# A change to a kernel

A Trainium2 kernel in raw Bass. Each change is traced through the code before it is run; then its result is given, and at the end why.

## The inputs

From the reference program:

~~~python
D_MODEL = 1024
BATCH = 1
SEQ = 512
DEPTH = 2
CHUNK = 64
N_A_LAYERS = DEPTH // 2
N_B_LAYERS = DEPTH - N_A_LAYERS
EPS = 1e-6
RET_HEADS = 4
RET_DK = D_MODEL // RET_HEADS
RET_DV = 2 * RET_DK
RET_QK = RET_HEADS * RET_DK
RET_V = RET_HEADS * RET_DV
RET_IN = 2 * RET_QK + 2 * RET_V
ROPE_BASE = 10000.0
DIFF_HEAD_DIM = 64
DIFF_HEADS = D_MODEL // (2 * DIFF_HEAD_DIM)
DIFF_QK = DIFF_HEADS * 2 * DIFF_HEAD_DIM
DIFF_V = DIFF_HEADS * 2 * DIFF_HEAD_DIM
Q_BLOCK = 128
N_GROUPS = 4
EXPERTS_PER_GROUP = 4
N_EXPERTS = N_GROUPS * EXPERTS_PER_GROUP
TOP_K_IN_GROUP = 2
EXPERT_HIDDEN = D_MODEL
ROUTE_BLOCK = 128
kernel_name = 'yoco_retention_diffattn_hmoe_adaln'
_drawn_inputs = setup_inputs
def setup_inputs(seed: int = 0) -> dict:
    key = jax.random.key(seed)
    ks = jax.random.split(key, 32)
    f32 = jnp.float32
    D = D_MODEL
    def nrm(k, shape, fan_in):
        return jax.random.normal(k, shape, f32) * (fan_in ** -0.5)
    def gain(k, shape):
        return 1.0 + 0.02 * jax.random.normal(k, shape, f32)
    def small(k, shape):
        return 0.01 * jax.random.normal(k, shape, f32)
    return {
        'x': jax.random.normal(ks[0], (BATCH, SEQ, D), f32),
        'c': jax.random.normal(ks[1], (BATCH, D), f32),
        'ada_w': nrm(ks[2], (DEPTH, D, 6 * D), D),
        'ada_b': small(ks[3], (DEPTH, 6 * D)),
        'norm_mix': gain(ks[4], (DEPTH, D)),
        'norm_ffn': gain(ks[5], (DEPTH, D)),
        'ret_w_in': nrm(ks[6], (N_A_LAYERS, D, RET_IN), D),
        'ret_gn': gain(ks[7], (N_A_LAYERS, RET_V)),
        'ret_w_out': nrm(ks[8], (N_A_LAYERS, RET_V, D), RET_V),
        'kv_ada_w': nrm(ks[9], (D, 2 * D), D),
        'kv_ada_b': small(ks[10], (2 * D,)),
        'kv_norm': gain(ks[11], (D,)),
        'kv_w': nrm(ks[12], (D, DIFF_QK + DIFF_V), D),
        'k_norm': gain(ks[13], (DIFF_HEAD_DIM,)),
        'diff_w_q': nrm(ks[14], (N_B_LAYERS, D, DIFF_QK), D),
        'q_norm': gain(ks[15], (N_B_LAYERS, DIFF_HEAD_DIM)),
        'diff_lam': 0.1 * jax.random.normal(ks[16], (N_B_LAYERS, 4, DIFF_HEAD_DIM), f32),
        'diff_subln': gain(ks[17], (N_B_LAYERS, 2 * DIFF_HEAD_DIM)),
        'diff_w_out': nrm(ks[18], (N_B_LAYERS, DIFF_V, D), DIFF_V),
        'moe_w_group': nrm(ks[19], (DEPTH, D, N_GROUPS), D),
        'moe_b_group': small(ks[20], (DEPTH, N_GROUPS)),
        'moe_w_expert': nrm(ks[21], (DEPTH, D, N_EXPERTS), D),
        'moe_b_expert': small(ks[22], (DEPTH, N_EXPERTS)),
        'moe_w1': nrm(ks[23], (DEPTH, N_EXPERTS, D, EXPERT_HIDDEN), D),
        'moe_w3': nrm(ks[24], (DEPTH, N_EXPERTS, D, EXPERT_HIDDEN), D),
        'moe_w2': nrm(ks[25], (DEPTH, N_EXPERTS, EXPERT_HIDDEN, D), EXPERT_HIDDEN),
    }
def setup_inputs(seed=0):
    import zlib
    import numpy as np
    out = dict(_drawn_inputs(seed))
    spreads = {}
    factors = {'kv_ada_b': 3.821,
     'kv_norm': 6.432,
     'k_norm': 6.265,
     'q_norm': 8.0,
     'diff_lam': 2.876,
     'diff_subln': 4.726,
     'moe_b_group': 3.62,
     'moe_b_expert': 3.964}
    for name, (base, spread) in spreads.items():
        noise = np.random.default_rng([zlib.crc32(name.encode()), seed]).standard_normal(out[name].shape)
        drawn = base * np.exp(spread * noise) if base else spread * noise
        out[name] = jnp.asarray(drawn.astype(out[name].dtype))
    for name, factor in factors.items():
        out[name] = (out[name] * factor).astype(out[name].dtype)
    return out
~~~

## The kernel

This version passes the check below. Parts that the changes do not touch are left out, as marked.

~~~python
import math
from contextlib import ExitStack
import numpy as np
import concourse.bass as bass
from concourse import mybir
from concourse.alu_op_type import AluOpType as ALU
F32 = mybir.dt.float32
F32R = mybir.dt.float32r
I32 = mybir.dt.int32
ACT = mybir.ActivationFunctionType
AX = mybir.AxisListType
ds = bass.ds
P = 128
T = 512
D = 1024
TT = T // P
KD = D // P
EPS = 1e-6
RH, RK, RV = 4, 256, 512
AHEADS, HD = 8, 64
LAMBDA_INIT = 0.8 - 0.6 * math.exp(-0.3)
CHUNK = 64
NG, EPG = 4, 4
NE = NG * EPG
# ... lines 25 to 28 left out
RING = 4
PRE_CHUNKS = 8
HEAD_CHUNKS, HEAD_SPLIT = 20, 8
MOE_CHUNKS = 12
MIX_CHUNKS = 16
HALVES = 28
HEAD_ORDER = [0, "a", "a", 1, "a", "a", 2, "a", "a", 3, "a", "a", 4, "a", "a", 5, "a", "a", 6, 7]
KV_SLOT = [0, 1, 2, 0, 1, 2, 0, 1]
# ... lines 37 to 52 left out
def build_trunk(nc, io, out, stop=None):
    ctx = ExitStack()
    def sb(name, shape, dt=F32):
        return ctx.enter_context(nc.sbuf_tensor(name, shape, dt))
    def sem(name):
        return ctx.enter_context(nc.semaphore(name))
    with ctx:
        AH = sb("act_hi", [P, KD, T], F32R)
        AL = sb("act_lo", [P, KD, T], F32R)
        BH = sb("act2_hi", [P, 2048], F32R)
# ... lines 63 to 65 left out
        PT = sb("pick", [P, TT, P], F32R)
        RAW = sb("w_raw", [P, RING, 2048])
        X = sb("x_res", [P, TT, D])
        TAB = sb("table", [P, 3 * P])
        ONES = sb("ones", [P, 2])
# ... lines 71 to 73 left out
        ident, tri, iota = TAB[:, 0:P], TAB[:, P:2 * P], TAB[:, 2 * P:3 * P]
# ... lines 75 to 80 left out
        sdv, lam_s = so, cT[:, 0:4]
        def sc(at, n):
            return SC[:, at:at + n]
# ... lines 84 to 94 left out
        AUX = ctx.enter_context(nc.psum_tensor("aux", [P, 4, 512], F32))
# ... lines 96 to 113 left out
        n_sd, n_rows, n_T, n_hi, n_lo = (sem(x) for x in ("n_sd", "n_rows", "n_T", "n_hi", "n_lo"))
# ... lines 115 to 117 left out
        acc_free = sem("acc_free")
# ... lines 119 to 122 left out
        x_done = sem("x_done")
        out_done = sem("out_done")
        ht_out, lg_ps, lg_exp, lg_in = sem("ht_out"), sem("lg_ps"), sem("lg_exp"), sem("lg_in")
        cnt_ready, rank_ps = sem("cnt_ready"), sem("rank_ps")
        routed, over_set, pick_ready, picked = sem("routed"), sem("over_set"), sem("pick_ready"), sem("picked")
# ... lines 128 to 136 left out
        a_sq, a_ss, a_sd, a_kn, a_T, a_kv = (sem(x) for x in ("a_sq", "a_ss", "a_sd", "a_kn", "a_T", "a_kv"))
        ks_in, s_ps, s_max, s_exp, s_a, s_aT, s_at = (sem(x) for x in ("ks_in", "s_ps", "s_max", "s_exp", "s_a", "s_aT", "s_at"))
        s_o, s_out, s_on, s_oT, s_ohi, s_olo = (sem(x) for x in ("s_o", "s_out", "s_on", "s_oT", "s_ohi", "s_olo"))
        lam_in, lam_sum, lam_exp, lam_ready = sem("lam_in"), sem("lam_sum"), sem("lam_exp"), sem("lam_ready")
        s_root = sem("s_root")
        out_free = sem("out_free")
        own = {e: sem(f"own_{e}") for e in ("act", "dve", "pool")}
        def hold(pool, s, value):
            pool.wait_ge(s, value)
            pool.sem_inc(pool_held, 1)
        class Own:
            def __init__(self, eng, name):
                self.eng, self.sem, self.base, self.n = eng, own[name], 0, 0
                self.pool = name == "pool"
            def step(self, ins):
                self.n += 1
                ins.then_inc(self.sem, 1)
                self.eng.wait_ge(self.sem, self.base + self.n)
                if self.pool:
                    self.eng.sem_inc(pool_held, 1)
# ... lines 157 to 163 left out
        C_HEAD = PRE_CHUNKS
        C_MOE0 = C_HEAD + RH * HEAD_CHUNKS
# ... lines 166 to 168 left out
        def moe_s(layer, n0):
            return S_MOE0 if layer == 0 else n0 * MOE_CHUNKS + (S_MOE0 + MIX_CHUNKS)
        def moe_arrived(layer, n0, slot):
            at = C_MOE0 // RING
            return at if layer == 0 else n0 * (MOE_CHUNKS // RING) + (at + [7, 5, 4, 0][slot])
        def load_chunk(eng, slot, src, kt, used):
            if used is not None:
                eng.wait_ge(raw_used, used)
                eng.sem_inc(sp_held, 1)
            eng.dma_start(RAW[:, slot, :].rearrange("p (k n) -> p k n", k=kt), src).then_inc(raw_arrived[slot], 16)
        def split_hi(eng, rslot, wslot, arrived, steps):
            eng.wait_ge(raw_arrived[rslot], 16 * arrived)
            if steps is not None:
                eng.wait_ge(pe_steps, steps)
            eng.activation(WH[:, wslot, :], RAW[:, rslot, :], ACT.Copy).then_inc(hi_done, 1)
        def split_lo(eng, rslot, wslot, arrived, steps, hi):
            eng.wait_ge(raw_arrived[rslot], 16 * arrived)
            if steps is not None:
                eng.wait_ge(pe_steps, steps)
            eng.wait_ge(hi_done, hi)
            eng.tensor_tensor(WL[:, wslot, :], RAW[:, rslot, :], WH[:, wslot, :].bitcast(F32),
                              ALU.subtract).then_inc(raw_used, 1)
        def mm3(out_ap, ah, al, wh, wl, first, last):
            nc.tensor.matmul(out_ap, ah, wh, start=first, stop=False)
            nc.tensor.matmul(out_ap, ah, wl, start=False, stop=False)
            return nc.tensor.matmul(out_ap, al, wh, start=False, stop=last)
        def norm_views(n):
            if n in (0, 1, 4):
# ... lines 197 to 204 stand in the diff
        rows2 = ada_rows.rearrange("(v h) n -> v (h n)", h=2)
        X_DONE = {1: 32, 2: 36, 3: 36, 4: 52, 5: 56}
        SD_BASE = {0: 0, 1: 4, 2: 8, 4: 12}
        def norm_pool(pool, n):
            v = norm_views(n)
            pool.dma_start(v["B"], rows2[NORM_ROWS[n]:NORM_ROWS[n] + 1, :].broadcast_to([P, D])).then_inc(mod_in, 16)
# ... lines 211 to 218 stand in the diff
                    act.wait_ge(x_done, X_DONE[n] - TT + t + 1)
                o.step(act.activation(v["J"], X[:, t, :], ACT.Square, accum_out=ss[:, t:t + 1]))
                act.activation(sdv[:, t:t + 1], ss[:, t:t + 1], ACT.Sqrt, bias=eps, scale=1.0 / D).then_inc(n_sd, 1)
        def norm_dve_rows(dve, n, t, o):
            v = norm_views(n)
            if t == 0:
                dve.wait_ge(mod_in, 48 * (n + 1))
                o.step(dve.scalar_tensor_tensor(v["S"], v["S"], 1.0, v["G"], ALU.add, ALU.mult))
            if n != 3:
                dve.wait_ge(n_sd, SD_BASE[n] + t + 1)
                o.step(dve.reciprocal(rstd[:, t:t + 1], sdv[:, t:t + 1]))
            hr = v["HR"][:, (t % 2) * D:(t % 2 + 1) * D]
            if t >= 2:
                dve.wait_ge(n_T, TT * n + t - 1)
            o.step(dve.scalar_tensor_tensor(hr, X[:, t, :], rstd[:, t:t + 1], v["S"], ALU.mult, ALU.mult))
            dve.tensor_tensor(hr, hr, v["B"], ALU.add).then_inc(n_rows, 1)
        def norm_pe(pe, n, t):
            hr = norm_views(n)["HR"][:, (t % 2) * D:(t % 2 + 1) * D]
            pe.wait_ge(n_rows, TT * n + t + 1)
            if t >= 2:
                if n in (1, 4):
                    pe.wait_ge(ht_out, TT * (n == 4) + t - 1)
                else:
                    pe.wait_ge(n_lo, TT * n + t - 1)
            for k in range(KD):
                q = 2 * (t % 2) + k // 4
                last = nc.tensor.transpose(AUX[:, q, (k % 4) * P:(k % 4 + 1) * P], hr[:, k * P:(k + 1) * P], ident)
# ... lines 246 to 253 stand in the diff
            dve.wait_ge(n_hi, TT * n + t + 1)
            dve.tensor_tensor(AL[:, :, t * P:(t + 1) * P], aux_pair(t), AH[:, :, t * P:(t + 1) * P].bitcast(F32),
                              ALU.subtract).then_inc(n_lo, 1)
        def norm_dve(dve, n, o):
            for t in range(TT):
                norm_dve_rows(dve, n, t, o)
                if t:
                    norm_dve_lo(dve, n, t - 1)
            norm_dve_lo(dve, n, TT - 1)
        def ada_acc(dve, o, q, buf, slots, arrived):
            for m in range(2):
# ... lines 265 to 274 left out
                dve.sem_inc(raw_used, 1)
            dve.sem_inc(ada_ready, 1)
        def ada_sum(pe, q, buf):
            pe.wait_ge(ada_ready, q + 1)
            pe.wait_ge(row_ready, q)
            nc.tensor.matmul(AUX[0:1, 3, :], ONES[:, 0:1], ACC1[buf], start=True, stop=True).then_inc(ada_ps, 1)
        def ada_row(dve, q):
            dve.wait_ge(ada_ps, q + 1)
            dve.wait_ge(bias_in, (q + 1) * 16)
            dve.tensor_tensor(ROW, AUX[0:1, 3, :], ROW, ALU.add).then_inc(row_ready, 1)
# ... lines 285 to 302 left out
        def free_steps(S):
            return S * 4 + 4
        def fin(S, t=3):
# ... lines 306 to 317 stand in the diff
                    else:
                        o, ks, n = ACC[:, t, :], range(4), 512
                    for k in ks:
                        kt = k if halves == 2 else 4 * q + k
                        last = mm3(o, ah(kt, t), al(kt, t), WH[:, slot, k * n:(k + 1) * n], WL[:, slot, k * n:(k + 1) * n],
                                   first=(k == 0 and (q == 0 or halves == 2)),
                                   last=(k == ks[-1] and (q == 1 or halves == 2)))
                    last.then_inc(pe_steps, 1)
                    if between:
                        between(q, t)
        def out_project(pe, S0, C0, w, q, ready):
            pe.wait_ge(raw_used, C0 + 5)
            for t in range(TT):
                if ready:
                    ready(t)
                pe.wait_ge(acc_free, w * 4 + (t + 1))
# ... lines 334 to 338 left out
        def hT(A):
            return lambda kt, t: A[:, kt, t * P:(t + 1) * P]
# ... lines 341 to 346 left out
        def expert_load(sp, layer, c0, b, expert, first):
            for m in range(MOE_CHUNKS):
                src = io[W_NAME[m // 4]][layer:layer + 1, ds(expert, 1), (m % 4) * 256:(m % 4 + 1) * 256, :]
# ... lines 350 to 355 stand in the diff
                pe.wait_ge(pick_ready, g + 1)
            for t in range(TT):
                for part, rows in enumerate((rows_hi, rows_lo)):
# ... lines 359 to 367 left out
        def expert_pe(pe, layer, c0, s0, b, B):
            g = B + layer
            def mms(m, x_hi, x_lo, bank):
                pe.wait_ge(raw_used, b * MOE_CHUNKS + c0 + (m + 5))
                for k in range(2):
                    kt = 2 * (m % 4) + k
                    for n in range(2):
                        at = k * 1024 + n * 512
                        last = mm3(ACC[:, bank + n, :], x_hi[:, kt * P:(kt + 1) * P], x_lo[:, kt * P:(kt + 1) * P],
                                   WH[:, m % RING, at:at + 512], WL[:, m % RING, at:at + 512],
                                   first=(kt == 0), last=(kt == KD - 1))
# ... lines 379 to 383 left out
            if not isinstance(B, int):
                pe.wait_ge(y_half_a, B)
                pe.wait_ge(y_half_v, B)
# ... lines 387 to 389 left out
            pe.wait_ge(hid_done, B + 1)
# ... lines 391 to 395 left out
            pe.wait_ge(hid_hi, B + 1)
            pe.wait_ge(hid_lo, B + 1)
# ... lines 398 to 413 left out
        def token_rows(act, g):
            act.wait_ge(picked, g + 1)
            act.activation(XR, AUX[:, 0:2, :].rearrange("p a n -> p (a n)"), ACT.Copy).then_inc(xr_done, 1)
        def tokens_hi(act, g):
            act.wait_ge(xt_T, g + 1)
            act.activation(XTH, AUX[:, 2:4, :].rearrange("p a n -> p (a n)"), ACT.Copy).then_inc(xt_hi, 1)
        def tokens_lo(dve, g):
# ... lines 421 to 435 stand in the diff
            for m in range(7, 11):
                hi(m)
            act.wait_ge(hid_T, B + 1)
            act.activation(HTH, up_pair, ACT.Copy).then_inc(hid_hi, 1)
            token_rows(act, B + (layer + 1))
            hi(11)
            tokens_hi(act, B + (layer + 1))
        def expert_dve(dve, layer, n0, c0, s0, b, B, first):
# ... lines 444 to 454 stand in the diff
            dve.tensor_tensor(HID, up_pair, SIL, ALU.mult).then_inc(hid_done, 1)
            lo(10)
            dve.wait_ge(hid_hi, B + 1)
# ... lines 458 to 470 left out
        EL, EA, O1, O2, CN, DS1 = (small(64, 16) for _ in range(6))
        CS = [small(24), small(24)]
        WTS, DEST, DD = small(8, 4), small(8, 4), small(8, 4)
        OVX, OVE = small(8 * 16, 16), small(8)
        BR = small(20)
# ... lines 476 to 482 stand in the diff
            return v.rearrange("p (o n) -> p o n", o=1).broadcast_to([parts, a, v.shape[1]])
# ... lines 484 to 496 stand in the diff
                hr = norm_views(n)["HR"][:, (t % 2) * D:(t % 2 + 1) * D]
                o.step(dve.tensor_tensor(rows_lo[:, t, :], hr, rows_hi[:, t, :].bitcast(F32), ALU.subtract))
                dve.sem_inc(n_lo, 1)
# ... lines 500 to 518 left out
            logits(TT - 1)
        def route_dve(dve, layer, o):
            st = o.step
# ... lines 522 to 527 stand in the diff
            st(dve.tensor_tensor(LG, ACC[:, 3, 0:80].rearrange("p (t n) -> p t n", n=20), row(BR, TT), ALU.add))
            gl, el = LG[:, :, 0:NG], LG[:, :, NG:20]
            st(dve.tensor_reduce(GM, gl, AX.X, ALU.max))
# ... lines 531 to 551 left out
            dve.sem_inc(cnt_ready, 1)
            dve.wait_ge(lg_exp, layer + 1)
            st(dve.tensor_reduce(GS, EXR[:, 0:16].rearrange("p (a b) -> p a b", b=4), AX.X, ALU.add))
            st(dve.tensor_scalar(WB, EXR[:, 16:20], 1.0, None, ALU.add))
            st(dve.tensor_tensor(GT, GS, WB, ALU.mult))
# ... lines 557 to 563 stand in the diff
            st(dve.tensor_copy(CS[0][:, 8:24], OB))
            for i, s in enumerate((1, 2, 4, 8)):
# ... lines 566 to 571 left out
            it = iota[0:1, 0:MAX_OVER].rearrange("p (a o) -> p a o", o=1).broadcast_to([1, MAX_OVER, NE])
            st(dve.tensor_tensor(ov, row(oend[0:1, :], MAX_OVER, 1), it, ALU.is_le))
            st(dve.tensor_reduce(OVE[0:1, 0:MAX_OVER], ov, AX.X, ALU.add))
# ... lines 575 to 581 stand in the diff
            st(dve.tensor_tensor(EA, EA, row(ADJ, TT), ALU.mult))
            st(dve.tensor_tensor(DS1, rank, row(E128, TT), ALU.add))
            st(dve.tensor_tensor(DS1, DS1, EA, ALU.add))
# ... lines 585 to 588 left out
            dve.sem_inc(routed, 1)
        def route_act(act, layer):
            act.wait_ge(cnt_ready, layer + 1)
# ... lines 592 to 610 stand in the diff
                st(pool.tensor_tensor(PT[:, t, :], PICKA, PICKB[:, t * P:(t + 1) * P], ALU.add))
            st(pool.tensor_scalar(DD.rearrange("p a b -> p (a b)"), DD.rearrange("p a b -> p (a b)"),
                                  -float(P), None, ALU.add))
            pool.sem_inc(pick_ready, 1)
        PICK_STEPS = 13
        def blocks(eng, layer, n0, body, own_steps=None):
            base = 0 if layer == 0 else n0
# ... lines 618 to 634 left out
        def combine_pool(pool, layer, N):
            hold(pool, y_store, N * 16 + 16 * RH)
            for t in range(TT):
                s = t % 2
                if t >= 2 or layer:
                    hold(pool, x_done, X_DONE[2 if layer == 0 else 5] - TT + t - 1)
                for k in range(2):
                    pool.indirect_dma_start(
# ... lines 643 to 654 stand in the diff
                s = t % 2
                y1, y2 = sc(D * s, D), sc(2048 + D * s, D)
                dve.wait_ge(back_in[s], 32 * (2 * layer + t // 2 + 1))
                dve.wait_ge(back_act, TT * layer + t + 1)
# ... lines 659 to 664 stand in the diff
        KS = [sc(10240, 512), sc(10752, 512)]
        JUNK = PT[:, 0, :]
        OUT = RAW[:, 1, :].rearrange("p (t j v) -> p t j v", t=TT, v=P)
# ... lines 668 to 673 left out
        def qk_norm_act(act, z, w, S, gain, dst, x_wait):
            def sq(t):
                act.wait_ge(pe_steps, fin(S, t))
                if x_wait is not None:
                    act.wait_ge(x_done, x_wait)
# ... lines 679 to 685 left out
            def out_T(t):
                act.wait_ge(a_T, z * 4 + (t + 1))
                act.activation(dst(t), AUX[:, t % 2, :].rearrange("p (h c) -> p h c", c=P), ACT.Copy,
                               scale=gain).then_inc(a_kv, 1)
# ... lines 690 to 697 left out
        def qk_norm_dve(dve, z, o):
            def ab(t):
                return st8a[:, 8 * (t % 2):8 * (t % 2) + 8], st8b[:, 8 * (t % 2):8 * (t % 2) + 8]
            def sums(t):
                dve.wait_ge(a_sq, z * 4 + (t + 1))
                dve.tensor_reduce(ab(t)[0], SQ[:, t % 2, :].rearrange("p (g d) -> p g d", d=HD), AX.X, ALU.add).then_inc(a_ss, 1)
            sums(0)
            for t in range(TT):
                if t + 1 < TT:
                    sums(t + 1)
                dve.wait_ge(a_sd, z * 4 + (t + 1))
                b = ab(t)[1]
                o.step(dve.reciprocal(b, b))
                if t >= 2:
                    dve.wait_ge(a_T, z * 4 + (t - 1))
                dve.tensor_tensor(KN[:, t % 2, :].rearrange("p (g d) -> p g d", d=HD),
                                  ACC[:, t, :].rearrange("p (g d) -> p g d", d=HD),
                                  col(b, HD), ALU.mult).then_inc(acc_free, 1)
        QK_STEPS = TT
        def qk_norm_pe(pe, z, w):
            for t in range(TT):
                pe.wait_ge(acc_free, w * 4 + (4 + t + 1))
                if t >= 2:
                    pe.wait_ge(a_kv, z * 4 + (t - 1))
# ... lines 722 to 736 left out
        def head_y_lo(dve, h, t):
            dve.wait_ge(y_hi, h * 4 + (t + 1))
            dve.tensor_tensor(bview(BL)[:, :, t * P:(t + 1) * P], AUX[:, t % 2, :].rearrange("p (k c) -> p k c", c=P),
                              bview(BH)[:, :, t * P:(t + 1) * P].bitcast(F32), ALU.subtract).then_inc(y_lo, 1)
        def bview(b):
            return b[:, :].rearrange("p (k t) -> p k t", t=T)
        def residual_add(dve, o, steps, q, t, gate, tmp):
# ... lines 744 to 746 left out
            dve.sem_inc(acc_free, 1)
            dve.tensor_tensor(X[:, t, cols], X[:, t, cols], tmp[:, t % 2, :], ALU.add).then_inc(x_done, 1)
        block = ctx.enter_context(nc.Block())
        @block.sync
        def _(sp):
            sp.dma_start(X[:, :, :], io["x"].rearrange("b (t p) d -> p (b t) d", p=P)).then_inc(x_in, 16)
            sp.wait_ge(started, 1)
# ... lines 754 to 772 left out
            def experts(layer, n0):
                c0 = moe_c(layer, n0)
                base = 0 if layer == 0 else n0
# ... lines 776 to 778 left out
                sp.wait_ge(over_set, layer + 1)
# ... lines 780 to 788 left out
            c0 = moe_c(1, n0) - MIX_CHUNKS
# ... lines 790 to 793 left out
            with sp.Fori(0, 2) as g:
                for i in range(4):
# ... lines 796 to 799 left out
                    if i == 2:
                        sp.wait_ge(out_free, g + 1)
                        sp.sem_inc(sp_held, 1)
# ... lines 803 to 810 stand in the diff
            o = Own(pool, "pool")
            pool.dma_start(cT, io["c"].rearrange("b (k p) -> p (b k)", p=P), allow_slow_non_contiguous=True).then_inc(c_in, 16)
# ... lines 813 to 824 left out
            pool.memset(PICKA, 0.0).then_inc(zero_set, 1)
            hold(pool, zero_set, 1)
            with pool.Fori(0, RH) as h:
                pool.dma_start(y_rows[ds(h * 2 * P + NE * P, 2 * P), :].rearrange("(p r) (k c) -> p (r k) c", p=P, c=P),
                               PICKA.rearrange("p (o c) -> p o c", o=1).broadcast_to([P, 16, P])).then_inc(y_store, 16)
# ... lines 830 to 845 left out
            def moe_prelude(n, gate_row):
# ... lines 847 to 851 left out
                pool.dma_start(BR[:, NG:20], io["moe_b_expert"][layer:layer + 1, :].broadcast_to([P, NE])).then_inc(lg_in, 16)
                hold(pool, x_done, X_DONE[n])
                pool.dma_start(GATE, rows2[gate_row:gate_row + 1, :].broadcast_to([P, D])).then_inc(gate_in, 16)
# ... lines 855 to 861 stand in the diff
                        y_out_pool(pool, layer, b - 1, B - 1)
                n, N = blocks(pool, layer, n0, body, (o, PICK_STEPS))
                y_out_pool(pool, layer, n - 1, N - 1)
# ... lines 865 to 871 left out
            if stop == 2:
                hold(pool, x_done, 36)
                for t in range(TT):
                    pool.dma_start(out[0, t * P:(t + 1) * P, :], X[:, t, :]).then_inc(out_done, 16)
# ... lines 876 to 884 stand in the diff
                for j in range(4):
                    if j >= 2:
                        hold(pool, s_ps, g * 16 + 4 * (j - 1))
# ... lines 888 to 904 left out
        def _(act):
# ... lines 906 to 911 left out
            with act.Fori(0, RH) as h:
                def hi(i):
                    _, slot, arrived = head_pos(h, AT_SPLIT[i])
                    split_hi(act, slot, i % RING, arrived, free_steps(h * HEAD_SPLIT + i))
# ... lines 916 to 923 left out
                for t in range(TT):
                    act.wait_ge(pe_steps, fin(h * HEAD_SPLIT + 3, t))
                    act.activation(V1[:, t, :], ACC[:, t, :], ACT.Copy).then_inc(acc_free, 1)
# ... lines 927 to 940 left out
                head_y_hi(act, h, TT - 1)
                o.leave(RH)
# ... lines 943 to 949 stand in the diff
                tokens_hi(act, base + layer)
# ... lines 951 to 965 stand in the diff
                for q in range(2):
                    m = 2 * u + q
                    split_hi(act, KV_SLOT[m], m % RING, a0[0] + (m // 3 + 1), free_steps(s0 + m))
                if u < 2:
                    qk_norm_act(act, u, u, s0 + 2 * u + 1, kn_g, lambda t, u=u: KT[:, 4 * u:4 * u + 4, t * P:(t + 1) * P], None)
                else:
# ... lines 972 to 977 stand in the diff
                    slot, arrived = mix_pos(g, i)
                    split_hi(act, slot, i % RING, arrived + a0[0], free_steps(g * 4 + s0 + (8 + i)))
# ... lines 980 to 993 left out
                def copy_T(u):
                    p, vis = u % 2, (UNITS[u][1] + 1) * P
                    act.wait_ge(s_aT, g * 16 + (u + 1))
                    act.activation(EE[:, p, 1, 0:vis], AUX[:, p, 0:vis], ACT.Copy).then_inc(s_at, 1)
                def take_out(u):
# ... lines 999 to 1003 left out
                    act.sem_inc(s_out, 1)
# ... lines 1005 to 1021 left out
        def _(pe):
# ... lines 1023 to 1028 left out
            pe.wait_ge(n_lo, TT)
            with pe.Fori(0, RH) as h:
                S = h * HEAD_SPLIT
# ... lines 1032 to 1074 left out
                pe.wait_ge(acc_free, h * 20 + 12)
# ... lines 1076 to 1093 left out
            def moe(layer, n0):
                moe_norm_pe(pe, 1 if layer == 0 else 4)
                route_pe(pe, layer)
                base = 0 if layer == 0 else n0
                pe.wait_ge(over_set, layer + 1)
                pe.wait_ge(routed, layer + 1)
                pe.wait_ge(n_lo, TT * (2 if layer == 0 else 5))
                pick_tokens(pe, base + layer, 0)
                pick_tokens(pe, base + layer, 1)
                transpose_tokens(pe, base + layer)
                c0, s0 = moe_c(layer, n0), moe_s(layer, n0)
                return blocks(pe, layer, n0, lambda b, B, first: expert_pe(pe, layer, c0, s0, b, B))[1]
# ... lines 1106 to 1117 stand in the diff
                norm_pe(pe, 3, t)
            pe.wait_ge(n_lo, TT * 4)
            with pe.Fori(0, 2) as g:
# ... lines 1121 to 1124 left out
                pe.wait_ge(a_kv, g * 4 + 12)
                pe.wait_ge(acc_free, w * 4 + 8)
                def scores(u):
# ... lines 1128 to 1133 left out
                    for t in range(2):
                        rows = slice(t * HD, (t + 1) * HD)
# ... lines 1136 to 1156 left out
                def o_T(t):
                    pe.wait_ge(s_on, g * 4 + (t + 1))
                    if t >= 2:
                        pe.wait_ge(s_olo, g * 4 + (t - 1))
# ... lines 1161 to 1172 left out
                for q in range(2):
                    out_project(pe, 2 + q, g * 4 + c0 + (10 + q), w + (1 + q), q,
                                (lambda t: pe.wait_ge(s_olo, g * 4 + (t + 1))) if q == 0 else None)
# ... lines 1176 to 1179 left out
        def _(dve):
# ... lines 1181 to 1183 left out
            dve.memset(credit, 0.0).then_inc(raw_used, RING)
# ... lines 1185 to 1196 left out
            with dve.Fori(0, RH) as h:
                o.enter(h, HEAD_STEPS)
                def lo(i):
                    _, slot, arrived = head_pos(h, AT_SPLIT[i])
                    split_lo(dve, slot, i % RING, arrived, free_steps(h * HEAD_SPLIT + i), h * HEAD_SPLIT + (i + 1))
# ... lines 1202 to 1212 left out
                for t in range(TT):
# ... lines 1214 to 1222 left out
                    dve.sem_inc(acc_free, 1)
# ... lines 1224 to 1229 left out
                    dve.sem_inc(rot_done, 1)
# ... lines 1231 to 1237 left out
                for m in range(TT):
                    dve.wait_ge(st_ps, h * 4 + (m + 1))
                    n = T - m * P
                    dve.tensor_tensor(ST[:, ST_AT[m]:ST_AT[m] + n], AUX[:, m % 3, 0:n], DEC[:, 0:n], ALU.mult).then_inc(st_done, 1)
# ... lines 1242 to 1254 left out
                for t in range(TT):
                    dve.wait_ge(silu_done, h * 4 + (t + 1))
                    dve.tensor_tensor(V1[:, t, :], V1[:, t, :], SG[:, t % 2, :], ALU.mult).then_inc(y_done, 1)
                    dve.sem_inc(acc_free, 1)
# ... lines 1259 to 1268 left out
                o.leave(RH)
            if stop == 1:
# ... lines 1271 to 1277 stand in the diff
                n, N = blocks(dve, layer, n0, lambda b, B, first: expert_dve(dve, layer, n0, c0, s0, b, B, first))
                y_out_dve(dve, n * MOE_CHUNKS + s0 - 1, N - 1)
                combine_dve(dve, layer, o, gate_count)
                return N
# ... lines 1282 to 1287 stand in the diff
                                         ALU.mult))
                o.step(dve.tensor_reduce(lam_s[:, i:i + 1], LAMT, AX.X, ALU.add))
            dve.wait_ge(cols_in, 16 * 5)
            o.step(dve.tensor_scalar(qn8, qn, HD ** -0.5, None, ALU.mult))
            dve.sem_inc(lam_sum, 1)
# ... lines 1293 to 1307 stand in the diff
                    slot, arrived = mix_pos(g, i)
                    S = g * 4 + s0 + (8 + i)
                    split_lo(dve, slot, i % RING, arrived + a0, free_steps(S), S + 1)
# ... lines 1311 to 1322 left out
                def mix(u):
# ... lines 1324 to 1328 left out
                    dve.scalar_tensor_tensor(EE[:, p, 0, 0:vis], EE[:, p, 1, 0:vis], r[:, 1:2], EE[:, p, 0, 0:vis],
                                             ALU.mult, ALU.add).then_inc(s_a, 1)
# ... lines 1331 to 1335 left out
                def o_lo(t):
                    dve.wait_ge(s_ohi, g * 4 + (t + 1))
                    dve.scalar_tensor_tensor(bview(BL)[:, :, t * P:(t + 1) * P], AUX[:, t % 2, :].rearrange("p (k c) -> p k c", c=P),
                                             subln, bview(BH)[:, :, t * P:(t + 1) * P].bitcast(F32),
                                             ALU.mult, ALU.subtract).then_inc(s_olo, 1)
# ... lines 1341 to 1354 left out
                dve.sem_inc(out_free, 1)
# ... lines 1356 to 1379 left out
~~~

## The check

Each version is built for the chip and then run in the instruction-level simulator with its race detector on. The run must end, and the outputs must be finite and agree with the reference within bounds. A version can fail by a data race, a semaphore race, a deadlock, NaN or inf, wrong values, a read of memory that it has not written, or a refusal by the build. The simulator fills memory that was never written with NaN and refuses most reads of bytes that still belong to an earlier tile.

## Change 1, to the kernel above

~~~diff
--- before.py
+++ after.py
@@ -197,8 +197,8 @@
                 return dict(HR=sc(0, 2048), S=sc(2048, 1024), B=sc(3072, 1024), G=sc(4096, 1024),
                             J=sc(5120, 1024) if n == 0 else sc(6400, 1024))
             if n == 2:
-                return dict(HR=sc(8192, 2048), S=sc(0, 1024), B=sc(1024, 1024), G=sc(2048, 1024), J=sc(4096, 1024))
-            return dict(HR=sc(8192, 2048), S=RAW[:, 3, 0:1024], B=RAW[:, 3, 1024:2048], G=sc(9216, 1024))
+                return dict(HR=sc(6144, 2048), S=sc(4096, 1024), B=sc(5120, 1024), G=sc(6144, 1024), J=BH[:, 0:1024])
+            return dict(HR=sc(8192, 2048), S=RAW[:, 3, 0:1024], B=RAW[:, 3, 1024:2048], G=sc(8192, 1024))
         NORM_ROWS = [0, 3, 6, 8, 11]
         NORM_GAIN = [io["norm_mix"][0:1, :], io["norm_ffn"][0:1, :], io["kv_norm"].rearrange("(a n) -> a n", a=1),
                      io["norm_mix"][1:2, :], io["norm_ffn"][1:2, :]]
@@ -211,8 +211,10 @@
             pool.dma_start(v["S"], rows2[NORM_ROWS[n] + 1:NORM_ROWS[n] + 2, :].broadcast_to([P, D])).then_inc(mod_in, 16)
             pool.dma_start(v["G"], NORM_GAIN[n].broadcast_to([P, D])).then_inc(mod_in, 16)
         def norm_act_stats(act, n, o):
-            v = norm_views(n)
-            for t in range(TT):
+            for t in range(TT):
+                norm_act_stat(act, n, t, o)
+        def norm_act_stat(act, n, t, o):
+                v = norm_views(n)
                 if n == 0:
                     act.wait_ge(x_in, 16)
                 else:
@@ -246,8 +248,8 @@
             last.then_inc(n_T, 1)
         def aux_pair(t):
             return AUX[:, 2 * (t % 2):2 * (t % 2) + 2, :].rearrange("p a (k c) -> p (a k) c", c=P)
-        def norm_act_hi(act, n):
-            for t in range(TT):
+        def norm_act_hi(act, n, tiles=range(TT)):
+            for t in tiles:
                 act.wait_ge(n_T, TT * n + t + 1)
                 act.activation(AH[:, :, t * P:(t + 1) * P], aux_pair(t), ACT.Copy).then_inc(n_hi, 1)
         def norm_dve_lo(dve, n, t):
@@ -306,12 +308,22 @@
             return S * 4 + (17 + t)
         AT_SPLIT = [HEAD_ORDER.index(x) for x in range(8)]
         AT_ADA = [[i for i, x in enumerate(HEAD_ORDER) if x == "a"][2 * j:2 * j + 2] for j in range(6)]
-        def project(pe, S0, C0s, w, ah, al, between=None, halves=1):
+        def normed(pe, n):
+            for t in range(TT - 1):
+                norm_pe(pe, n, t)
+            def before(t):
+                if t == 1:
+                    norm_pe(pe, n, TT - 1)
+                pe.wait_ge(n_lo, TT * n + t + 1)
+            return before
+        def project(pe, S0, C0s, w, ah, al, between=None, halves=1, before=None):
             for q in range(2):
                 pe.wait_ge(raw_used, C0s[q] + 5)
                 slot = (S0[1] + q) % RING
                 for t in range(TT):
                     if q == 0:
+                        if before:
+                            before(t)
                         pe.wait_ge(acc_free, w * 4 + (t + 1))
                     if halves == 2:
                         o, ks, n = ACC[:, t, q * 256:(q + 1) * 256], range(KD), 256
@@ -350,6 +362,10 @@
                 used = b * MOE_CHUNKS + c0 + (m + 1)
                 if first and layer == 1 and m < RING:
                     used = c0 + 4
+                    if m == 1:
+                        sp.wait_ge(out_free, 3)
+                    if m == 3:
+                        sp.wait_ge(x_done, X_DONE[4])
                 load_chunk(sp, m % RING, src.rearrange("o e (k p) n -> p (o e k) n", p=P), 2, used)
         def pick_tokens(pe, g, n):
             if n == 0:
@@ -421,15 +437,23 @@
             dve.wait_ge(xt_hi, g + 1)
             dve.tensor_tensor(XTL, AUX[:, 2:4, :].rearrange("p a n -> p (a n)"), XTH.bitcast(F32),
                               ALU.subtract).then_inc(xt_lo, 1)
+        def first_hi(act, layer, n0, ms):
+            s0 = moe_s(layer, n0)
+            for m in ms:
+                split_hi(act, m, m, moe_arrived(layer, n0, m) + 1, free_steps(s0 + m))
+        def first_lo(dve, layer, n0, ms):
+            s0 = moe_s(layer, n0)
+            for m in ms:
+                split_lo(dve, m, m, moe_arrived(layer, n0, m) + 1, free_steps(s0 + m), s0 + (m + 1))
         def expert_act(act, layer, n0, s0, b, B, first):
             def hi(m):
                 split_hi(act, m % RING, m % RING, b * 3 + moe_arrived(layer, n0, m % RING) + (m // RING + 1),
                          free_steps(b * MOE_CHUNKS + s0 + m))
-            for m in range(3):
-                hi(m)
             if not first:
+                for m in range(3):
+                    hi(m)
                 y_out_act(act, b * MOE_CHUNKS + s0 - 1, B - 1)
-            for m in range(3, 7):
+            for m in range(RING if first else 3, 7):
                 hi(m)
             act.wait_ge(pe_steps, fin(b * MOE_CHUNKS + s0 + 3))
             act.activation(SIL, gate_pair, ACT.Silu).then_inc(act_g, 1)
@@ -444,11 +468,11 @@
             def lo(m):
                 split_lo(dve, m % RING, m % RING, b * 3 + moe_arrived(layer, n0, m % RING) + (m // RING + 1),
                          free_steps(b * MOE_CHUNKS + s0 + m), b * MOE_CHUNKS + s0 + (m + 1))
-            for m in range(3):
-                lo(m)
             if not first:
+                for m in range(3):
+                    lo(m)
                 y_out_dve(dve, b * MOE_CHUNKS + s0 - 1, B - 1)
-            for m in range(3, 10):
+            for m in range(RING if first else 3, 10):
                 lo(m)
             dve.wait_ge(pe_steps, fin(b * MOE_CHUNKS + s0 + 7))
             dve.wait_ge(act_g, B + 1)
@@ -476,7 +500,8 @@
         assert at[0] <= 10240 + 200, at
         WR = sc(7424, 160).rearrange("p (k n) -> p k n", n=20)
         HTF = sc(5120, 1024).rearrange("p (k c) -> p k c", c=P)
-        PICKA, PICKB = sc(10500, 128), sc(10628, 512)
+        PICKA, PICKB, PICKD = sc(10500, 128), sc(10628, 512), sc(7744, 128)
+        BEFORE, RANK = sc(7600, 80).rearrange("p (t e) -> p t e", e=NE), sc(7680, 64).rearrange("p (t e) -> p t e", e=NE)
         def col(v, n):
             return v.rearrange("p (a o) -> p a o", o=1).broadcast_to([P, v.shape[1], n])
         def row(v, a, parts=P):
@@ -484,13 +509,17 @@
         def moe_norm_act(act, n, o):
             layer = int(n == 4)
             norm_act_stats(act, n, o)
-            for t in range(TT):
+            def rows(t):
                 act.wait_ge(n_rows, TT * n + t + 1)
                 hr = norm_views(n)["HR"][:, (t % 2) * D:(t % 2 + 1) * D]
                 act.activation(rows_hi[:, t, :], hr, ACT.Copy).then_inc(n_hi, 1)
+            for t in range(TT):
+                if t < TT - 1:
+                    rows(t)
                 act.wait_ge(n_T, TT * n + t + 1)
                 act.wait_ge(lg_ps, TT * layer + t)
                 act.activation(HTF, aux_pair(t), ACT.Copy).then_inc(ht_out, 1)
+            rows(TT - 1)
         def moe_norm_dve(dve, n, o):
             def lo(t):
                 dve.wait_ge(n_hi, TT * n + t + 1)
@@ -522,6 +551,7 @@
             st(dve.tensor_scalar(RV4, iota[:, 0:NG], -1.0, float(NG), ALU.mult, ALU.add))
             st(dve.tensor_scalar(RV16, iota[:, 0:NE], -1.0, float(NE), ALU.mult, ALU.add))
             st(dve.tensor_scalar(E128, iota[:, 0:NE], float(P), None, ALU.mult))
+            st(dve.memset(BEFORE[:, 0, :], 0.0))
             st(dve.memset(CS[0], 0.0))
             st(dve.memset(CS[1], 0.0))
             dve.wait_ge(lg_ps, TT * (layer + 1))
@@ -557,7 +587,9 @@
             st(dve.reciprocal(WTS[:, 0, :], GT))
             st(dve.tensor_tensor(WTS[:, 1, :], WTS[:, 0, :], EXR[:, 16:20], ALU.mult))
             dve.wait_ge(rank_ps, layer + 1)
-            tot = AUX[:, 1, 0:NE]
+            for t in range(TT):
+                st(dve.tensor_tensor(BEFORE[:, t + 1, :], BEFORE[:, t, :], AUX[:, 1, t * NE:(t + 1) * NE], ALU.add))
+            tot = BEFORE[:, TT, :]
             st(dve.tensor_scalar(OB, tot, float(P), None, ALU.is_gt))
             st(dve.scalar_tensor_tensor(OB, tot, 2.0 * P, OB, ALU.is_gt, ALU.add))
             st(dve.scalar_tensor_tensor(OB, tot, 3.0 * P, OB, ALU.is_gt, ALU.add))
@@ -575,7 +607,8 @@
             st(dve.tensor_scalar(OVE[0:1, 0:MAX_OVER], OVE[0:1, 0:MAX_OVER], float(NE - 1), None, ALU.min))
             st(dve.tensor_copy(OEI[0:1, 0:MAX_OVER], OVE[0:1, 0:MAX_OVER]))
             dve.sem_inc(over_set, 1)
-            rank = AUX[:, 0, 0:64].rearrange("p (t e) -> p t e", e=NE)
+            rank = RANK
+            st(dve.tensor_tensor(rank, AUX[:, 0, 0:64].rearrange("p (t e) -> p t e", e=NE), BEFORE[:, 0:TT, :], ALU.add))
             st(dve.scalar_tensor_tensor(ADJ, OST, float(P), E128, ALU.mult, ALU.subtract))
             st(dve.tensor_scalar(ADJ, ADJ, float((NE - 1) * P), None, ALU.add))
             st(dve.tensor_scalar(EA, rank, float(P), None, ALU.is_ge))
@@ -592,19 +625,18 @@
             act.activation(EXR, EX, ACT.Exp).then_inc(lg_exp, 1)
         def route_pe(pe, layer):
             pe.wait_ge(cnt_ready, layer + 1)
-            ones = ONES[:, 0:1].to_broadcast([P, P])
-            for t in range(TT):
-                for j in range(t + 1):
-                    nc.tensor.matmul(AUX[:, 0, t * NE:(t + 1) * NE], tri if j == t else ones, CN[:, j, :],
-                                     start=(j == 0), stop=(j == t))
-            for j in range(TT):
-                last = nc.tensor.matmul(AUX[:, 1, 0:NE], ones, CN[:, j, :], start=(j == 0), stop=(j == TT - 1))
-            last.then_inc(rank_ps, 1)
-        def build_pick(pool, g, o, first=False):
+            counts = CN.rearrange("p t e -> p (t e)")
+            nc.tensor.matmul(AUX[:, 0, 0:TT * NE], tri, counts, start=True, stop=True)
+            nc.tensor.matmul(AUX[:, 1, 0:TT * NE], ONES[:, 0:1].to_broadcast([P, P]), counts, start=True,
+                             stop=True).then_inc(rank_ps, 1)
+        def first_pick(dve, o):
+            for t in range(TT):
+                o.step(dve.tensor_scalar(PICKD, iota, DEST[:, 1, t:t + 1], None, ALU.is_equal))
+                o.step(dve.scalar_tensor_tensor(PT[:, t, :], iota, DEST[:, 0, t:t + 1], PICKD, ALU.is_equal, ALU.add))
+            dve.sem_inc(pick_ready, 1)
+        def build_pick(pool, g, o):
             st = o.step
             hold(pool, picked, g)
-            if first:
-                st(pool.tensor_copy(DD, DEST))
             for t in range(TT):
                 st(pool.tensor_scalar(PICKB[:, t * P:(t + 1) * P], iota, DD[:, 1, t:t + 1], None, ALU.is_equal))
                 st(pool.tensor_scalar(PICKA, iota, DD[:, 0, t:t + 1], None, ALU.is_equal))
@@ -643,12 +675,20 @@
                         out=sc(2048 * k + D * s, D), out_offset=None, in_=y_rows,
                         in_offset=bass.IndirectOffsetOnAxis(ap=DESTI[:, k * TT + t:k * TT + t + 1], axis=0),
                     ).then_inc(back_in[s], 16)
-        def combine_act(act, layer):
+        def combine_act(act, layer, o):
             for t in range(TT):
                 s = t % 2
                 act.wait_ge(back_in[s], 32 * (2 * layer + t // 2 + 1))
                 y1 = sc(D * s, D)
                 act.activation(y1, y1, ACT.Copy, scale=WTS[:, 0, t:t + 1]).then_inc(back_act, 1)
+                if layer == 0:
+                    if t >= 1:
+                        norm_act_stat(act, 2, t - 1, o)
+                    if t >= 2:
+                        norm_act_hi(act, 2, [t - 2])
+            if layer == 0:
+                norm_act_stat(act, 2, TT - 1, o)
+                norm_act_hi(act, 2, [TT - 2, TT - 1])
         def combine_dve(dve, layer, o, gate_count):
             dve.wait_ge(gate_in, 16 * gate_count)
             for t in range(TT):
@@ -659,6 +699,15 @@
                 o.step(dve.scalar_tensor_tensor(y2, y2, WTS[:, 1, t:t + 1], y1, ALU.mult, ALU.add))
                 o.step(dve.tensor_tensor(y2, y2, GATE, ALU.mult))
                 dve.tensor_tensor(X[:, t, :], X[:, t, :], y2, ALU.add).then_inc(x_done, 1)
+                if layer == 0:
+                    if t >= 1:
+                        norm_dve_rows(dve, 2, t - 1, o)
+                    if t >= 2:
+                        norm_dve_lo(dve, 2, t - 2)
+            if layer == 0:
+                norm_dve_rows(dve, 2, TT - 1, o)
+                norm_dve_lo(dve, 2, TT - 2)
+                norm_dve_lo(dve, 2, TT - 1)
         KT = sc(0, 4096).rearrange("p (h t) -> p h t", h=AHEADS)
         VV = sc(4096, 4096).rearrange("p (t n) -> p t n", t=TT)
         QT = sc(8192, 2048).rearrange("p (h t) -> p h t", h=4)
@@ -803,8 +852,6 @@
                     load_chunk(sp, mix_pos(g, i)[0], src, 4, g * 4 + c0 + (8 + i + (3 if i % 2 else 2)))
             if stop == 3:
                 return
-            sp.wait_ge(s_olo, 2 * TT)
-            sp.wait_ge(x_done, X_DONE[4])
             experts(1, n0)
         @block.gpsimd
         def _(pool):
@@ -855,7 +902,10 @@
             def moe(layer, n0):
                 base = 0 if layer == 0 else n0
                 hold(pool, routed, layer + 1)
-                build_pick(pool, base + layer, o, first=True)
+                o.step(pool.tensor_scalar(DD.rearrange("p a b -> p (a b)"), DEST.rearrange("p a b -> p (a b)"),
+                                          -float(P), None, ALU.add))
+                if layer == 0:
+                    norm_pool(pool, 2)
                 def body(b, B, first):
                     build_pick(pool, B + (layer + 1), o)
                     if not first:
@@ -876,9 +926,8 @@
                 hold(pool, out_done, 64)
                 return
             hold(pool, x_done, X_DONE[2])
-            norm_pool(pool, 2)
             pool.dma_start(LAMV, io["diff_lam"].rearrange("o a d -> o (a d)").broadcast_to([P, 4 * HD])).then_inc(lam_in, 16)
-            hold(pool, acc_free, 84 + 16)
+            hold(pool, a_kv, 8)
             norm_pool(pool, 3)
             with pool.Fori(0, 2) as g:
                 hold(pool, a_kv, g * 4 + 12)
@@ -943,7 +992,9 @@
             if stop == 1:
                 return
             def moe(layer, n0):
+                first_hi(act, layer, n0, [0, 1])
                 moe_norm_act(act, 1 if layer == 0 else 4, o)
+                first_hi(act, layer, n0, [2, 3])
                 route_act(act, layer)
                 base = 0 if layer == 0 else n0
                 token_rows(act, base + layer)
@@ -951,15 +1002,11 @@
                 s0 = moe_s(layer, n0)
                 n, N = blocks(act, layer, n0, lambda b, B, first: expert_act(act, layer, n0, s0, b, B, first))
                 y_out_act(act, n * MOE_CHUNKS + s0 - 1, N - 1)
-                combine_act(act, layer)
+                combine_act(act, layer, o)
                 return N
             n0 = moe(0, None)
             if stop == 2:
                 return
-            act.wait_ge(lam_sum, 1)
-            act.activation(lam_s[:, 2:4], lam_s[:, 0:2], ACT.Exp).then_inc(lam_exp, 1)
-            norm_act_stats(act, 2, o)
-            norm_act_hi(act, 2)
             s0 = moe_s(1, n0) - MIX_CHUNKS
             a0 = [n0 * 3 + (C_MOE0 // RING)] * 3
             for u in range(4):
@@ -972,6 +1019,8 @@
                     for t in range(TT):
                         act.wait_ge(pe_steps, fin(s0 + 2 * u + 1, t))
                         act.activation(VV[:, t, (u - 2) * 512:(u - 1) * 512], ACC[:, t, :], ACT.Copy).then_inc(acc_free, 1)
+            act.wait_ge(lam_sum, 1)
+            act.activation(lam_s[:, 2:4], lam_s[:, 0:2], ACT.Exp).then_inc(lam_exp, 1)
             norm_act_hi(act, 3)
             with act.Fori(0, 2) as g:
                 def hi(i):
@@ -1106,12 +1155,11 @@
             n0 = moe(0, None)
             if stop == 2:
                 return
-            for t in range(TT):
-                norm_pe(pe, 2, t)
-            pe.wait_ge(n_lo, TT * 3)
+            before = normed(pe, 2)
             c0, s0 = moe_c(1, n0) - MIX_CHUNKS, moe_s(1, n0) - MIX_CHUNKS
             for u in range(4):
-                project(pe, (s0, 2 * u), (c0 + 2 * u, c0 + 2 * u + 1), 20 + u, hT(AH), hT(AL))
+                project(pe, (s0, 2 * u), (c0 + 2 * u, c0 + 2 * u + 1), 20 + u, hT(AH), hT(AL),
+                        before=before if u == 0 else None)
                 if u < 2:
                     qk_norm_pe(pe, u, 20 + u)
             for t in range(TT):
@@ -1271,7 +1319,10 @@
                 return
             def moe(layer, n0, gate_count):
                 moe_norm_dve(dve, 1 if layer == 0 else 4, o)
+                first_lo(dve, layer, n0, [0, 1])
                 route_dve(dve, layer, o)
+                first_pick(dve, o)
+                first_lo(dve, layer, n0, [2, 3])
                 base = 0 if layer == 0 else n0
                 tokens_lo(dve, base + layer)
                 c0, s0 = moe_c(layer, n0), moe_s(layer, n0)
@@ -1282,6 +1333,14 @@
             n0 = moe(0, None, 2)
             if stop == 2:
                 return
+            s0 = moe_s(1, n0) - MIX_CHUNKS
+            a0 = n0 * 3 + (C_MOE0 // RING)
+            for u in range(4):
+                for q in range(2):
+                    m = 2 * u + q
+                    split_lo(dve, KV_SLOT[m], m % RING, a0 + (m // 3 + 1), free_steps(s0 + m), s0 + m + 1)
+                if u < 2:
+                    qk_norm_dve(dve, u, o)
             dve.wait_ge(lam_in, 16)
             for i in range(2):
                 o.step(dve.tensor_tensor(LAMT, LAMV[:, 2 * i * HD:(2 * i + 1) * HD], LAMV[:, (2 * i + 1) * HD:(2 * i + 2) * HD],
@@ -1293,15 +1352,6 @@
             dve.wait_ge(lam_exp, 1)
             o.step(dve.tensor_tensor(nlam, lam_s[:, 3:4], lam_s[:, 2:3], ALU.subtract))
             o.step(dve.tensor_scalar(nlam, nlam, -LAMBDA_INIT, None, ALU.add))
-            norm_dve(dve, 2, o)
-            s0 = moe_s(1, n0) - MIX_CHUNKS
-            a0 = n0 * 3 + (C_MOE0 // RING)
-            for u in range(4):
-                for q in range(2):
-                    m = 2 * u + q
-                    split_lo(dve, KV_SLOT[m], m % RING, a0 + (m // 3 + 1), free_steps(s0 + m), s0 + m + 1)
-                if u < 2:
-                    qk_norm_dve(dve, u, o)
             norm_dve(dve, 3, o)
             with dve.Fori(0, 2) as g:
                 def lo(i):
~~~

### Trace

1. Hunks in order.
   - `norm_views`: moves SC views for n=2 and n=3, and puts J in `BH`.
   - `norm_act_stat`, `norm_act_hi(tiles)`: per-tile forms.
   - `normed`, `project(before=)`: PE issues `norm_pe(2, 3)` inside the first projection.
   - `expert_load`: waits on `out_free` 3 and `x_done` for RAW slots 1 and 3.
   - `first_hi`, `first_lo`, `expert_act`, `expert_dve`: the first block's chunks 0 to 3 are split earlier.
   - `BEFORE`, `RANK`, `PICKD`: new SC scratch. `moe_norm_act` is reordered.
   - `route_dve`, `route_pe`: two matmuls into AUX banks 0 and 1, prefix sums on VectorE.
   - `first_pick` on VectorE; `build_pick` loses its `first` argument.
   - `combine_act`, `combine_dve`: norm 2 is interleaved for layer 0.
   - SP loses two waits. Pool issues `norm_pool(2)` early and holds on `a_kv` 8. The lambda work and the KV splits move.

2. Norm 2 views. S is 4096..5120, B 5120..6144, HR 6144..8192, G 6144..7168. G lies inside HR. At t=0 `norm_dve_rows` waits `mod_in` 144 and steps `S = (S+1)*G` with its own wait before HR is written, so G is dead by then. The combine's y1 and y2 occupy 0..4096 and miss all of these. The early DMA into 4096..7168 follows `routed`, so HTF (5120..6144), last read before `lg_ps`, is finished. Where the expert buffers sit is left out.

3. J in `BH` for norm 2. Could PE or VectorE still read token data there? `combine_act` first waits `back_in`. That follows the gathers, which hold on all of `y_store`, and the final stores depend on `y_out_dve` and `y_out_act` of the last block. The blocks' reads come before those, so J is written late enough.

4. Routing. With `counts` [P, 64], bank 0 gets tri times the counts and bank 1 the column totals. `BEFORE[:, t+1]` is `BEFORE[:, t]` plus total t, for t=0..3, using 5*16 = 80 columns, the declared size. `BEFORE[:, 4]` is the old total, and bank 0 plus `BEFORE[:, 0:4]` is the old rank. The memset of row 0 precedes its read. `rank_ps` sits on the second matmul, and matmuls complete in program order as the Trainium skill's TensorE page states. The arithmetic agrees.

5. Picks. `first_pick` compares iota with DEST itself. Pool sets DD to DEST-128 after `routed`, which is the second block's target. `build_pick` still makes 4*3+1 = 13 own steps, equal to `PICK_STEPS`. The block loop's count is kept.

6. `out_free` 3: is it reachable? The printed increment is one per trip of `Fori(0, 2)`, giving 2. A starting credit could stand in the left-out lines: `acc_free` also needs a credit, since `hold(pool, acc_free, 84 + 16)` is 24*4 plus 4, and its credit is not printed. The deciding line is left out, so this remains open.

7. The new norm 2 pipeline, with TT=4, so its counts begin at 8. VectorE in `combine_dve(layer=0)` runs: rows(0) in trip 1; rows(1), lo(0) in trip 2; rows(2), lo(1) in trip 3; then rows(3), lo(2), lo(3).
   - rows(2) waits `n_T` 9, given by `norm_pe(2, 0)`.
   - rows(3) waits `n_T` 10, given by `norm_pe(2, 1)`.
   - lo(2) waits `n_hi` 11, hence `n_T` 11. `norm_pe(2, 2)` waits `n_rows` 11 and `n_lo` 9, both reachable.
   
   PE issues those three tiles in `for t in range(TT - 1)`, so everything up to lo(2) proceeds.

8. The last tile. `norm_dve_lo(dve, 2, TT - 1)` waits `n_hi` 8+3+1 = 12. ScalarE's `norm_act_hi(act, 2, [TT - 2, TT - 1])` waits `n_T` 12 before giving it. `n_T` 12 comes only from `norm_pe(pe, 2, 3)`. PE now issues that inside `before(1)`, from `project` at q=0, t=1.

   Before reaching t=0, `project` executes `pe.wait_ge(raw_used, C0s[q] + 5)`. For u=0 and q=0 that is `raw_used` >= c0+5, with c0 = `moe_c(1, n0) - MIX_CHUNKS`, the index of the first KV chunk.

9. Can `raw_used` be c0+5 by then? `dve.memset(credit, 0.0).then_inc(raw_used, RING)` gives 4, and each finished chunk adds 1. Before chunk c0 is split the count is c0+4. The same convention appears in `expert_pe`, which waits `c0 + (m + 5)` for chunk m, meaning chunk m is already split. The missing increment is therefore `split_lo` of KV chunk m=0.

   The changed VectorE program places that `split_lo` in `for u in range(4)` after `n0 = moe(0, None, 2)`. That call ends with `combine_dve`, whose last instruction stream is lo(2), lo(3). VectorE cannot reach the split until lo(3) has passed.

10. Is there a way round the ring? `first_lo` and `expert_dve` split only the MoE's own 12 chunks per block, already counted in c0. SP and Pool do not increment `raw_used` in the printed lines. `split_hi` on ScalarE increments only `hi_done`, and it too stands after `combine_act`, whose last wait is `n_T` 12. The ring is: PE waits `raw_used` c0+5; VectorE must first pass lo(3), waiting `n_hi` 12; ScalarE waits `n_T` 12; PE must first pass its wait. No schedule or block count n0 breaks it. In the version before, PE issued all four `norm_pe(2, t)` ahead of `project`, so lo(3) could finish.

11. Remaining places. Pool's `a_kv` 8 hold covers both key norms; later VV writes end at SC 8192 while G for norm 3 starts there. `first_hi` [0, 1] needs `free_steps(s0 + 1)`, steps that earlier projections supply. Neither is met sooner than the ring of step 10.

12. Weighing: the `out_free` question is open and would lie later, in layer 1. The cycle among PE, VectorE and ScalarE between layer 0's combine and the first KV projection occurs on every schedule. The forecast is that the run stops there for ever.

Verdict before the run: it deadlocks (chance of passing: 3 in 100).

### Result

The version deadlocked.

~~~text
DeadlockException: Deadlock detected!
simulate(): machine quiescent with 7 timeline(s) still parked — deadlock:
  Core 0: DVE waits for ACT, ACT waits for PE, PE waits for DVE.
  The program has branches, so an instruction said to be still to come may never run.
  Core 0: DVE is stuck at I-8831 (TensorTensor, kernel.py:257): n_hi (Sem124) is 11 and must be >= 12. ACT I-2519 (Activation, kernel.py:254) would add 1, but ACT is stuck at it; 8 more instructions would add to it.
  Core 0: ACT is stuck at I-2519 (Activation, kernel.py:254): n_T (Sem123) is 11 and must be >= 12. PE I-5370 (Matmult, kernel.py:247) would add 1, but comes 21 instructions after I-5348, where PE is stuck; 8 more instructions would add to it.
  Core 0: PE is stuck at I-5348 (EventSemaphore, just before kernel.py:192): raw_used (Sem104) is 308 and must be >= 309. DVE I-8849 (TensorTensor, kernel.py:189) would add 1, but comes 4 instructions after I-8831, where DVE is stuck; 47 more instructions would add to it.
  Core 0: SP is stuck at I-526 (EventSemaphore, just before kernel.py:178): raw_used (Sem104) is 308 and must be >= 309. DVE I-8849 (TensorTensor, kernel.py:189) would add 1, but comes 4 instructions after I-8831, where DVE is stuck; 47 more instructions would add to it.
  Core 0: PL is stuck at I-1397 (EventSemaphore, just before kernel.py:210): a_kv (Sem179) is 0 and must be >= 8. ACT I-2562 (Activation, kernel.py:737) would add 1, but comes 15 instructions after I-2519, where ACT is stuck; 11 more instructions would add to it.
~~~

## Trying a fix

Steps 8 to 10 found this ring: VectorE lacks n_hi 12, ScalarE n_T 12, PE raw_used 309. SP and Pool wait behind it. KV chunk 0 must be split before tile 3's hi and lo; moving just those keeps PE's late norm_pe.

~~~diff
--- before.py
+++ after.py
@@ -689,5 +689,5 @@
             if layer == 0:
                 norm_act_stat(act, 2, TT - 1, o)
-                norm_act_hi(act, 2, [TT - 2, TT - 1])
+                norm_act_hi(act, 2, [TT - 2])
         def combine_dve(dve, layer, o, gate_count):
             dve.wait_ge(gate_in, 16 * gate_count)
@@ -708,5 +708,4 @@
                 norm_dve_rows(dve, 2, TT - 1, o)
                 norm_dve_lo(dve, 2, TT - 2)
-                norm_dve_lo(dve, 2, TT - 1)
         KT = sc(0, 4096).rearrange("p (h t) -> p h t", h=AHEADS)
         VV = sc(4096, 4096).rearrange("p (t n) -> p t n", t=TT)
@@ -1014,4 +1013,6 @@
                     m = 2 * u + q
                     split_hi(act, KV_SLOT[m], m % RING, a0[0] + (m // 3 + 1), free_steps(s0 + m))
+                    if m == 0:
+                        norm_act_hi(act, 2, [TT - 1])
                 if u < 2:
                     qk_norm_act(act, u, u, s0 + 2 * u + 1, kn_g, lambda t, u=u: KT[:, 4 * u:4 * u + 4, t * P:(t + 1) * P], None)
@@ -1340,4 +1341,6 @@
                     m = 2 * u + q
                     split_lo(dve, KV_SLOT[m], m % RING, a0 + (m // 3 + 1), free_steps(s0 + m), s0 + m + 1)
+                    if m == 0:
+                        norm_dve_lo(dve, 2, TT - 1)
                 if u < 2:
                     qk_norm_dve(dve, u, o)
~~~

Chunk 0's split waits only for its load and for expert steps already due, so raw_used reaches 309, PE runs tile 0, then norm_pe(2, 3), and n_T, n_hi and n_lo reach 12. Counts and own steps stay the same. The risk lies in what the ring hid: out_free 3 needs a starting credit in left-out lines, which the old separate s_olo wait makes likely, and the lambda scratch and norm 3 views are unproven. Passing is the likelier outcome. Chance of passing: 77 in 100.

The patched version passed the check.

The run confirms that splitting KV chunk 0 ahead of tile 3's `n_hi` and `n_lo` work opens the ring, and that `out_free` reaches 3; the patched version was not run on a chip. It cures the fault and keeps PE's late `norm_pe`. With `stop == 2`, PE still returns before `normed` while `combine_act` waits for `n_T` 9.

## Why change 1 failed

The rule comes from the code: each engine executes its waits in program order, so an increment that stands behind a blocked wait cannot help to release it. Before the change, PE issued every `norm_pe(pe, 2, t)` ahead of `project`, which protected the order. A chip would hang too (not run); the Trainium skill's "Debugging Trainium Hangs" page names an unsatisfiable set of semaphore waits as a cause.

The trace in hindsight. The forecast was right and its cause is the real one; steps 8 to 10 decided it. One remark is false: step 11 says that neither of its two places is met sooner than the ring, but `moe(0, None)` runs `first_hi(act, layer, n0, [0, 1])` for layer 0 before `moe_norm_act`, and so before `combine_act`. The run passed that wait, and the verdict does not rest on the remark. Step 6 left open whether `out_free` reaches 3. The patched version keeps that wait and ends, so 3 is reached; where the remaining increment stands is not printed. Steps 2 and 3 leaned on left-out buffer positions, and step 11 on unprinted earlier steps; the patched version keeps those accesses, which clears them in the simulator only.

To carry over. When work on one engine is moved behind further waits of that engine, such as part of a normalisation moved inside a projection, list every wait that now stands before it, and check that the engine supplying each increment does not first wait for the moved work's result, directly or through another engine.
